# A change to a kernel

A Trainium2 kernel in Tile for eight cores. Each change is traced through the code before it is run; then its result is given, and at the end why.

## The inputs

From the reference program:

~~~python
D_MODEL = 1024
BATCH = 1
SEQ = 2048
DEPTH = 2
PLE_DIM = 256
RET_HEADS = 4
RET_HEAD_DIM = 128
SB_HEADS = 4
SB_HEAD_DIM = 128
RET_WIDTH = RET_HEADS * RET_HEAD_DIM
SB_WIDTH = SB_HEADS * SB_HEAD_DIM
EVEN_WIDTH = RET_WIDTH + SB_WIDTH
EVEN_PROJ = 4 * RET_WIDTH + 4 * SB_WIDTH
RET_CHUNK = 128
SB_BLOCK = 128
ROPE_BASE = 10000.0
RWKV_HEAD_DIM = 64
RWKV_HEADS = D_MODEL // RWKV_HEAD_DIM
DECAY_LORA = 64
ICLR_LORA = 64
VRES_LORA = 32
N_EVEN = (DEPTH + 1) // 2
N_ODD = DEPTH // 2
N_VRES = max(N_ODD - 1, 0)
RMS_EPS = 1e-6
GN_EPS = 1e-5
LNX_EPS = 64e-5
kernel_name = "hybrid_retention_stickbreak_rwkv7_ple"
_drawn_inputs = setup_float32
def setup_float32(seed: int = 0) -> dict:
    key = jax.random.key(0)
    ks = jax.random.split(key, 32)
    nrm = lambda kk, shape, s: jax.random.normal(kk, shape, jnp.float32) * s
    uni = lambda kk, shape: jax.random.uniform(kk, shape, jnp.float32)
    D = D_MODEL
    return {
        "x": nrm(ks[0], (BATCH, SEQ, D), 1.0),
        "p": nrm(ks[1], (DEPTH, BATCH, SEQ, PLE_DIM), 1.0),
        "norm_gain": 1.0 + nrm(ks[2], (DEPTH, D), 0.1),
        "final_gain": 1.0 + nrm(ks[3], (D,), 0.1),
        "ple_proj": nrm(ks[4], (DEPTH, PLE_DIM, D), PLE_DIM ** -0.5),
        "ple_gate": nrm(ks[5], (DEPTH, D, D), D ** -0.5),
        "even_w_in": nrm(ks[6], (N_EVEN, D, EVEN_PROJ), D ** -0.5),
        "even_w_out": nrm(ks[7], (N_EVEN, EVEN_WIDTH, D), EVEN_WIDTH ** -0.5),
        "ret_gn_gain": 1.0 + nrm(ks[8], (N_EVEN, RET_WIDTH), 0.1),
        "odd_mu": uni(ks[9], (N_ODD, 6, D)),
        "odd_w_in": nrm(ks[10], (N_ODD, 4, D, D), D ** -0.5),
        "odd_w_out": nrm(ks[11], (N_ODD, D, D), D ** -0.5),
        "rwkv_w0": -6.0 + 5.0 * uni(ks[12], (N_ODD, D)),
        "rwkv_w1": nrm(ks[13], (N_ODD, D, DECAY_LORA), D ** -0.5),
        "rwkv_w2": nrm(ks[14], (N_ODD, DECAY_LORA, D), 0.1 * DECAY_LORA ** -0.5),
        "rwkv_a0": nrm(ks[15], (N_ODD, D), 0.1),
        "rwkv_a1": nrm(ks[16], (N_ODD, D, ICLR_LORA), D ** -0.5),
        "rwkv_a2": nrm(ks[17], (N_ODD, ICLR_LORA, D), 0.1 * ICLR_LORA ** -0.5),
        "rwkv_v0": 1.0 + nrm(ks[18], (N_VRES, D), 0.1),
        "rwkv_v1": nrm(ks[19], (N_VRES, D, VRES_LORA), D ** -0.5),
        "rwkv_v2": nrm(ks[20], (N_VRES, VRES_LORA, D), 0.1 * VRES_LORA ** -0.5),
        "rwkv_k_k": 0.85 + nrm(ks[21], (N_ODD, D), 0.1),
        "rwkv_k_a": 1.0 + nrm(ks[22], (N_ODD, D), 0.1),
        "rwkv_r_k": nrm(ks[23], (N_ODD, RWKV_HEADS, RWKV_HEAD_DIM), 0.1),
        "rwkv_lnx_gain": 1.0 + nrm(ks[24], (N_ODD, D), 0.1),
        "rwkv_lnx_bias": nrm(ks[25], (N_ODD, D), 0.02),
    }
def setup_float32(seed=0):
    import zlib
    import numpy as np
    out = dict(_drawn_inputs(seed))
    spreads = {}
    factors = {'rwkv_w1': 8.0,
     'rwkv_w2': 8.0,
     'rwkv_a0': 3.966,
     'rwkv_a1': 3.974,
     'rwkv_a2': 4.009,
     'rwkv_lnx_bias': 8.0}
    for name, (base, spread) in spreads.items():
        noise = np.random.default_rng([zlib.crc32(name.encode()), seed]).standard_normal(out[name].shape)
        drawn = base * np.exp(spread * noise) if base else spread * noise
        out[name] = __import__('jax').numpy.asarray(drawn.astype(out[name].dtype))
    for name, factor in factors.items():
        out[name] = (out[name] * factor).astype(out[name].dtype)
    return out
def setup_inputs():
    return {k: jnp.asarray(v).astype(jnp.bfloat16) for k, v in setup_float32(0).items()}
~~~

## The kernel

This version passes the check below. Parts that the changes do not touch are left out, as marked.

~~~python
import numpy as np
import concourse.bass as bass
from concourse import mybir
from contextlib import ExitStack
BF = mybir.dt.bfloat16
F32 = mybir.dt.float32
AF = mybir.ActivationFunctionType
OP = mybir.AluOpType
PSUM = bass.MemoryType.PSUM
G8 = [list(range(8))]
def input_shard_spec():
    return {
# ... lines 13 to 15 left out
def _core_consts():
# ... lines 17 to 39 left out
    qd = np.zeros((8, 128, 128))
# ... lines 41 to 43 left out
        qd[c] = np.exp((128 * p + ar + 1) * lg)[None, :]
    return np.concatenate([out, qd], axis=2).astype(np.float32)
def _shared_consts():
    P = 128
    cols = []
    ident = np.eye(P)
# ... lines 50 to 52 left out
    kk = np.arange(P)
# ... lines 54 to 59 left out
    cols.append(np.ones((P, P)) / 128)
# ... lines 61 to 64 left out
    st = lambda m: np.concatenate([m, m], 0)
    cols.append(st(np.concatenate([strict, -incl], 1)))
    cols.append(st(np.concatenate([strict, incl], 1)))
    i64 = np.eye(64)
    cols.append(st(i64))
# ... lines 70 to 72 left out
    cols.append(st(-lvl(1)))
    cols.append(st(i64 - lvl(1).T))
    for b in (2, 4, 8, 16, 32):
        cols.append(st(i64 - lvl(b)))
    return np.concatenate(cols, 1).astype(np.float32)
def kernel(tc, ins, outs):
    nc = tc.nc
    V, A, Pl, T = nc.vector, nc.scalar, nc.gpsimd, nc.tensor
    import ml_dtypes
    cc_dram = nc.inline_tensor(_core_consts(), name="core_consts")
    sc_dram = nc.inline_tensor(_shared_consts().astype(ml_dtypes.bfloat16), name="shared_consts")
    out = outs[0]
    es = ExitStack()
    def flat(ap, s):
        return ap.rearrange(s)
    with es:
        cst = es.enter_context(tc.sbuf_pool(name="cst", bufs=1))
        wp = es.enter_context(tc.sbuf_pool(name="wp", bufs=1))
        act0 = es.enter_context(tc.sbuf_pool(name="act0", bufs=1))
        def open_pool(stack, name, bufs=1):
            return stack.enter_context(tc.tile_pool(name=name, bufs=bufs, reuse_waits="tile"))
        l0 = ExitStack()
        wm = open_pool(l0, "wm0")
        a0 = open_pool(l0, "a0")
        l0a = ExitStack()
# ... lines 98 to 105 stand in the diff
        x2 = ins["x"]
# ... lines 107 to 114 stand in the diff
        for r, nm in ((8, "rwkv_w0"), (9, "rwkv_a0"), (10, "rwkv_k_k"), (11, "rwkv_k_a"), (13, "rwkv_lnx_bias")):
# ... lines 116 to 122 stand in the diff
            return t
# ... lines 124 to 157 stand in the diff
        nL = sc[:, 384:512]
        bones = sc[:, 512:640]
        bones64 = sc[:, 640:768]
        ones128 = sc[:, 768:896]
        maskA = sc[:, 896:1024]
        maskB = sc[:, 1024:1152]
        I64 = sc[:, 1152:1216]
        nm1 = sc[:, 1216:1280]
        sg1T = sc[:, 1280:1344]
        sgl = [sc[:, 1344 + 64 * k:1408 + 64 * k] for k in range(5)]
        epsr = cst.tile([128, 4], F32, name="epsr")
        V.memset(epsr[:, 0:1], 1e-5)
# ... lines 170 to 177 stand in the diff
        def ps2(dt=F32):
# ... lines 179 to 221 stand in the diff
        rB = a0.tile([128, 8, 640], BF, name="rB", tag="rB")
        def exchange(dst, src):
            with tc.collective(replica_groups=G8, shared_outs=[dst[:]], sems=1) as c:
                (r,) = c.sems
                n = c.remote_dma_broadcast_einops(dst[:], src[:], remote_sem=r, rearrange="R p S f -> S p R f")
                c.wait_inc(r, n, acquire=[dst[:]])
        def nat(q):
            ps = ps2()
            for t in range(2):
                for k in range(8):
                    T.matmul(ps[:, 512 * t:512 * t + 512], lhsT=hn[:, k, 128 * t:128 * t + 128], rhs=W[q][:, k, :], start=(k == 0), stop=(k == 7))
            return ps
        def rope(ps, name):
            o = act.tile([128, 2, 4, 128], BF, name=name, tag="qk")
            t1 = act.tile([128, 2, 4, 128], BF, name="t1", tag="t1")
            t2 = act.tile([128, 2, 4, 128], BF, name="t2", tag="t2")
            x4 = ps[:].rearrange("p (t g f) -> p t g f", t=2, g=8)
            cosv = cc[:, 0:128].rearrange("p (t f) -> p t f", t=2).unsqueeze(2)
            V.tensor_tensor(t1[:].rearrange("p t h (a f) -> p t (h a) f", a=2), x4, cosv.broadcast_to([128, 2, 8, 64]), op=OP.mult)
            x5 = ps[:].rearrange("p (t h a f) -> p t h a f", t=2, h=4, a=2)
            t25 = t2[:].rearrange("p t h (a f) -> p t h a f", a=2)
            for a in range(2):
                sv = cc[:, 256 - 128 * a:384 - 128 * a].rearrange("p (t f) -> p t f", t=2).unsqueeze(2).broadcast_to([128, 2, 4, 64])
                V.tensor_tensor(t25[:, :, :, a, :], x5[:, :, :, 1 - a, :], sv, op=OP.mult)
            V.tensor_tensor(o[:], t1[:], t2[:], op=OP.add)
            return o
        def head_tr(src):
            ps = ps1(BF)
            for h in range(4):
                for t in range(2):
                    T.transpose(ps[:, 256 * h + 128 * t:256 * h + 128 * t + 128], src[:, t, h, :], ident)
            return ps
        def dup(buf, o, n):
            bv = buf[:].rearrange("p (h d) f -> p h d f", d=2)
# ... lines 256 to 273 stand in the diff
            for h in range(4):
                for k in range(8):
                    T.matmul(ps[:, 256 * h:256 * h + 256], lhsT=W[q][:, k, 128 * h:128 * h + 128], rhs=hn[:, k, 0:256], start=(k == 0), stop=(k == 7))
            return ps
        pkb = projT(5, 256, None)
        A.copy(d0(sB, 128, 256), pkb[:].rearrange("p (h f) -> p h f", h=4))
        dup(sB, 128, 256)
        pqb = projT(4, 256, None)
        A.mul(sB[:, :, 0:128], pqb[:].rearrange("p (r f) -> p r f", r=8), 128.0 ** -0.5)
        pvb = nat(6)
# ... lines 284 to 301 stand in the diff
                for t in range(2):
                    o = 512 * l + 256 * k + 128 * t
                    T.transpose(ppt[:, o:o + 128], pn[:, l, t, 128 * k:128 * k + 128], ident)
        pT = act0.tile([128, 2, 2, 258], BF, name="pT")
        A.copy(pT[:, :, :, 0:256].rearrange("p l k t -> p (l k) t"), ppt[:].rearrange("p (l t) -> p l t", l=4))
        pph = ps1()
# ... lines 308 to 323 stand in the diff
        sm = act.tile([128, 8, 2, 128], BF, name="sm", tag="sm")
        retm = cc[:, 384:640].unsqueeze(1).broadcast_to([128, 4, 256])
        for g in range(2):
            ps = ps2()
            for ii in range(4):
                i = 4 * g + ii
                for t in range(2):
                    T.matmul(ps[:, 256 * ii + 128 * t:256 * ii + 128 * t + 128], lhsT=rA[:, i, 128 + 128 * t:256 + 128 * t], rhs=rA[:, i, 0:128], start=True, stop=True)
            V.tensor_tensor(sm[:, 4 * g:4 * g + 4, :, :].rearrange("p i t f -> p i (t f)"), ps[:].rearrange("p (i f) -> p i f", i=4), retm, op=OP.mult)
        pkv = ps2()
        for i in range(7):
            for t in range(2):
                T.matmul(pkv[:, 128 * i:128 * i + 128], lhsT=kd[:, i, t, :], rhs=rA[:, i, 640 + 128 * t:768 + 128 * t], start=(t == 0), stop=(t == 1))
        Sf = act.tile([128, 7, 128], F32, name="Sf")
        for i in range(7):
            if i == 0:
# ... lines 340 to 347 stand in the diff
            for t in range(2):
# ... lines 349 to 371 stand in the diff
        for hf in range(2):
# ... lines 373 to 459 stand in the diff
        l1 = ExitStack()
        a1s = open_pool(l1, "a1s")
        l1a = ExitStack()
        act = open_pool(l1a, "a1a")
        xx = act.tile([128, 8, 256], BF, name="xx")
        V.tensor_tensor(xx[:, :, 1:256], hn1[:, :, 0:255], hn1[:, :, 1:256], op=OP.subtract)
        V.tensor_tensor(xx[:, :, 0:1], hn1[:, :, 256:257], hn1[:, :, 0:1], op=OP.subtract)
        def lerp(pi):
            xs = act.tile([128, 8, 256], BF, name="xs", tag="xs", bufs=2)
            for k in range(8):
                V.tensor_scalar(xs[:, k, :], xx[:, k, :], vt[:, k, 2 + pi:3 + pi], None, op0=OP.mult)
            V.tensor_tensor(xs[:], xs[:], hn1[:, :, 0:256], op=OP.add)
            return xs
# ... lines 473 to 478 left out
        pw = ps1()
        for k in range(8):
            T.matmul(pw[0:64, 0:256], lhsT=lw1[:, k, 0:64], rhs=xw[:, k, :], start=(k == 0), stop=(k == 7))
# ... lines 482 to 484 left out
        pa = ps1()
        for k in range(8):
            T.matmul(pa[0:64, 0:256], lhsT=lw1[:, k, 64:128], rhs=xa[:, k, :], start=(k == 0), stop=(k == 7))
        ta = act.tile([64, 256], BF, name="ta")
        A.copy(ta[:], pa[0:64, 0:256])
        ld = buf("ld", F32, "F1")
        av = buf("av")
        for f in range(0, 8, 4):
            ps = ps2()
            for a in range(4):
                T.matmul(ps[:, 256 * a:256 * a + 256], lhsT=lw2[:, 0, 128 * (f + a):128 * (f + a) + 128], rhs=tw[:], start=True, stop=True)
            for a in range(4):
                A.activation(ld[:, f + a, :], ps[:, 256 * a:256 * a + 256], AF.Sigmoid, bias=vt[:, f + a, 8:9])
            ps = ps2()
# ... lines 499 to 516 left out
        V.tensor_tensor(gc[:].rearrange("p k (n f) -> p k n f", f=64), gcum[:].rearrange("p k (n f) -> p k n f", f=64), scf[:, :, 4:8].unsqueeze(3).broadcast_to([128, 8, 4, 64]), op=OP.subtract)
        V.tensor_copy(scf[:, :, 0:4], gc[:].rearrange("p k (n f) -> p k n f", f=64)[:, :, :, 63])
        V.tensor_copy(sC[:, :, 1280:1288], scf[:])
        V.tensor_tensor(sC[:, :, 1288:1296], scf[:], sC[:, :, 1280:1288], op=OP.subtract)
        gx = ld
        Pl.tensor_tensor(gx[:], gc[:], ld[:], op=OP.subtract)
        def proj1(pi, q):
            xs = lerp(pi)
            r = []
            for hf in range(2):
                ps = ps2()
                for a in range(4):
                    for k in range(8):
                        T.matmul(ps[:, 256 * a:256 * a + 256], lhsT=W1[q, hf][:, k, 128 * a:128 * a + 128], rhs=xs[:, k, :], start=(k == 0), stop=(k == 7))
                r.append(ps)
            return r
        hv = lambda t, hf: t[:, 4 * hf:4 * hf + 4, :]
        p4 = lambda ps: ps[:].rearrange("p (a f) -> p a f", a=4)
        omka = cst.tile([128, 8], F32, name="omka")
        V.tensor_scalar(omka[:], vt[:, :, 11], -1.0, 1.0, op0=OP.mult, op1=OP.add)
        am = buf("am", BF, "am")
        for k in range(8):
            V.tensor_scalar(am[:, k, :], av[:, k, :], vt[:, k, 11:12], omka[:, k:k + 1], op0=OP.mult, op1=OP.add)
        ee = buf("ee", BF, "ee")
        en = buf("en", BF, "en")
        ex = buf("ex", BF, "ex")
        A.activation(ee[:], gc[:], AF.Exp, scale=-cdec)
        A.activation(en[:], gc[:], AF.Exp, scale=cdec)
        A.activation(ex[:], gx[:], AF.Exp, scale=-cdec)
        kp = buf("kp", BF, "kp")
        f1 = act.tile([128, 2, 8, 256], BF, name="f1", tag="F1")
        kkT, ksq = f1[:, 0], f1[:, 1]
        f2 = act.tile([128, 2, 8, 256], BF, name="f2", tag="F2")
# ... lines 550 to 555 stand in the diff
            V.tensor_scalar(kkT[:, k, :], kT[:, k, :], vt[:, k, 10:11], None, op0=OP.mult)
        V.tensor_tensor(ksq, kkT, kkT, op=OP.mult)
        for hf in range(2):
            ps = ps2()
            for a in range(4):
                T.matmul(ps[:, 256 * a:256 * a + 256], lhsT=bones, rhs=ksq[:, 4 * hf + a, :], start=True, stop=True)
            ksm = act.tile([128, 1024], F32, name="ksm", tag="ksm", bufs=1)
            V.tensor_scalar(ksm[:], ps[:], 1e-24, None, op0=OP.max)
            A.activation(ksm[:], ksm[:], AF.Ln, scale=float(2.0 ** 20))
            A.activation(hv(rkn, hf), ksm[:].rearrange("p (a f) -> p a f", a=4), AF.Exp, scale=-0.5, bias=epsr[:, 2:3])
        V.tensor_tensor(kkT, kkT, rkn, op=OP.mult)
        V.tensor_tensor(sC[:, :, 0:256], kkT, ex[:], op=OP.mult)
# ... lines 568 to 570 left out
        for hf, ps in enumerate(proj1(2, 2)):
            A.copy(hv(vT, hf), p4(ps))
        for hf in range(2):
            ptr = ps2(BF)
            for a in range(4):
                for t in range(2):
                    T.transpose(ptr[:, 256 * a + 128 * t:256 * a + 128 * t + 128], vT[:, 4 * hf + a, 128 * t:128 * t + 128], ident)
            A.copy(sC[:, 4 * hf:4 * hf + 4, 1024:1280], ptr[:, 0:1024].rearrange("p (a f) -> p a f", a=4))
        bon = buf("bon", BF, "bon")
        for hf, ps in enumerate(proj1(0, 0)):
            V.tensor_tensor(sC[:, 4 * hf:4 * hf + 4, 256:512], p4(ps), hv(ee, hf), op=OP.mult)
            V.tensor_tensor(hv(bon, hf), p4(ps), hv(kp, hf), op=OP.mult)
        exchange(rC, sC)
        sg1 = buf("sg1", BF, "sg1", a1s)
        for hf, ps in enumerate(proj1(3, 3)):
            A.activation(hv(sg1, hf), p4(ps), AF.Sigmoid)
            V.tensor_tensor(hv(sg1, hf), p4(ps), hv(sg1, hf), op=OP.mult)
        for k in range(8):
            V.tensor_scalar(bon[:, k, :], bon[:, k, :], vt[:, k, 12:13], None, op0=OP.mult)
        bv = buf("bv", BF, "bv", a1s)
        for hf in range(2):
            ps = ps2()
            for a in range(4):
                T.matmul(ps[:, 256 * a:256 * a + 256], lhsT=bones, rhs=bon[:, 4 * hf + a, :], start=True, stop=True)
# ... lines 595 to 602 left out
        wm = open_pool(l1b, "wm1")
# ... lines 604 to 630 left out
        def group(g):
# ... lines 632 to 668 left out
            for ti, off in enumerate((0, 512, 768)):
                for j in range(4):
                    o = 512 * ti + 128 * j
                    src = rC[:, 2 * g + j // 2, off + 128 * (j % 2):off + 128 * (j % 2) + 128]
# ... lines 673 to 717 left out
            pp = ps2()
            pq2 = ps2()
            for (h, j, c) in qs:
                q = hj(h, j)
                rr = slice(64 * c, 64 * c + 64)
                hh = slice(64 * h, 64 * h + 64)
# ... lines 724 to 746 left out
            for j in range(4):
                for c in range(2):
                    n = 8 * g + 2 * j + c
                    o = 64 * (2 * j + c)
                    for h in range(2):
                        hh = slice(64 * h, 64 * h + 64)
# ... lines 753 to 757 left out
            for j in range(4):
                for c in range(2):
                    n = 8 * g + 2 * j + c
                    o = 64 * (4 * c + j)
                    for h in range(2):
                        hh = slice(64 * h, 64 * h + 64)
# ... lines 764 to 814 left out
        for t in range(2):
# ... lines 816 to 838 left out
            with tc.collective(replica_groups=G8, shared_outs=[fa[:]], sems=1) as c:
                (r,) = c.sems
                n_ = c.remote_dma_broadcast_einops(fa[:], fo[:, t, :], remote_sem=r, repeat="R p f -> S p R f")
                c.wait_inc(r, n_, acquire=[fa[:]])
# ... lines 843 to 848 left out
~~~

## The check

Each version is built for the chip and then run in the instruction-level simulator with its race detector on. The run must end, and the outputs must be finite and agree with the reference within bounds. A version can fail by a data race, a semaphore race, a deadlock, NaN or inf, wrong values, a read of memory that it has not written, or a refusal by the build. The simulator fills memory that was never written with NaN and refuses most reads of bytes that still belong to an earlier tile. Tile gives a tile its slot at its first write; tiles of one tag take their slots in the order in which the code first writes them, while other ready work may be reordered; a deadlock over slots is found when the kernel is built. The race detector takes semaphore waits and drains, with what follows from them, as order. Queue order serves between TensorE's matmuls and transposes, except in the row-tile case below; on another engine it does not order a compute instruction's write after an earlier compute instruction's read, whatever the distance. It also counts as data races, when nothing orders them, two engines on one PSUM bank and 32-partition quadrant, reads included; two matmuls from different row tiles of one tiling mode into one bank and quadrant; and two Pool instructions in which different Q7 cores both read or both write the same 16 partitions, the cores being counted from each operand's start partition. A wait on an engine's compute instruction covers its earlier compute instructions. Most reads of SBUF or PSUM bytes last written under another tensor's name are refused, padding included.

## Change 1, to the kernel above

~~~diff
--- before.py
+++ after.py
@@ -98,8 +98,9 @@
         act = open_pool(l0a, "a0a")
         pid = nc.sync.partition_id()
         ms_pre = ExitStack()
-        ms_pre.enter_context(tc.manual_schedule(engines={mybir.EngineType.Activation, mybir.EngineType.SP}))
-        A.preload_act_table_set("natural_log_exp_and_others")
+        ms_pre.enter_context(tc.manual_schedule())
+        sc = cst.tile([128, 1664], BF, name="sc")
+        nc.scalar.dma_start(out=sc[:, 0:128], in_=sc_dram[:, 0:128])
         vr0 = act.tile([2, 1024], BF, name="vr0")
         nc.scalar.dma_start(out=vr0[:], in_=ins["norm_gain"][:, :])
         xn = act.tile([128, 3, 1024], BF, name="xn", tag="xn")
@@ -107,8 +108,8 @@
         nc.sync.dma_start(out=xn[:, 0:2, :], in_=x2[0, bass.ds(pid * 256, 256), :].rearrange("(t p) d -> p t d", p=128))
         prow = (pid * 256 + 2047) % 2048
         nc.sync.dma_start(out=xn[0:1, 2, :], in_=x2[0, bass.ds(prow, 1), :])
-        sc = cst.tile([128, 1664], BF, name="sc")
-        nc.scalar.dma_start(out=sc[:], in_=sc_dram[:, :])
+        nc.scalar.dma_start(out=sc[:, 128:1664], in_=sc_dram[:, 128:1664])
+        A.preload_act_table_set("natural_log_exp_and_others")
         vr = act.tile([16, 1024], BF, name="vr")
         V.memset(vr[:], 0.0)
         Pl.dma_start(out=vr[2:8, :], in_=ins["odd_mu"][0, :, :])
@@ -116,7 +117,7 @@
             Pl.dma_start(out=vr[r:r + 1, :], in_=ins[nm][:, :])
         Pl.dma_start(out=vr[12:13, :], in_=ins["rwkv_r_k"][:, :, :].rearrange("a h n -> a (h n)"))
         Pl.dma_start(out=vr[14:15, 0:128], in_=ins["ret_gn_gain"][:, :])
-        Pl.dma_start(out=vr[15:16, 0:128], in_=ins["rwkv_lnx_gain"][:, :])
+        nc.scalar.dma_start(out=vr[15:16, 0:128], in_=ins["rwkv_lnx_gain"][:, :])
         def load_w(src, tag, n, bufs, eng, pool=None):
             t = (pool or wp).tile([128, 8, n], BF, name=tag, tag=tag, bufs=bufs)
             eng.dma_start(out=t[:], in_=src.rearrange("(k p) f -> p k f", p=128))
@@ -124,34 +125,19 @@
         win = ins["even_w_in"]
         W = {}
         cc = cst.tile([128, 1028], F32, name="cc")
-        order0 = (0, 1, 2, 5, 4, 6, 3, 7)
         pn = act.tile([128, 2, 2, 256], BF, name="pn")
         pnh = act.tile([1, 256], BF, name="pnh")
-        for n, q in enumerate(order0):
+        def load0(q):
             W[q] = load_w(win[0, :, 512 * q:512 * q + 512], "wb", 512, 6, nc.sync)
-            if n == 0:
-                nc.sync.dma_start(out=cc[:], in_=cc_dram[bass.ds(pid, 1), :, :].rearrange("a p f -> p (a f)"))
-            if n == 5:
-                for l in range(2):
-                    nc.sync.dma_start(out=pn[:, l, :, :], in_=ins["p"][l, 0, bass.ds(pid * 256, 256), :].rearrange("(t p) d -> p t d", p=128))
-                nc.sync.dma_start(out=pnh[:], in_=ins["p"][0, 0, bass.ds(prow, 1), :])
-        wout0 = load_w(ins["even_w_out"][0], "wmo", 1024, 1, nc.sync, wm)
-        wgate0 = load_w(ins["ple_gate"][0], "wmg", 1024, 1, nc.sync, wm)
+        load0(1)
+        nc.sync.dma_start(out=cc[:], in_=cc_dram[bass.ds(pid, 1), :, :].rearrange("a p f -> p (a f)"))
+        for q in (0, 2, 5, 4, 6):
+            load0(q)
         wple = []
         def load_ple(l):
             t = wp.tile([128, 2, 1024], BF, name=f"wple{l}", tag=f"wple{l}")
             nc.sync.dma_start(out=t[:], in_=ins["ple_proj"][l].rearrange("(k p) f -> p k f", p=128))
             wple.append(t)
-        load_ple(0)
-        fgb = cst.tile([128, 1024], BF, name="fgb")
-        lw1 = wp.tile([128, 8, 128], BF, name="lw1")
-        nc.sync.dma_start(out=lw1[:, :, 0:64], in_=ins["rwkv_w1"][0].rearrange("(k p) f -> p k f", p=128))
-        nc.sync.dma_start(out=lw1[:, :, 64:128], in_=ins["rwkv_a1"][0].rearrange("(k p) f -> p k f", p=128))
-        lw2 = wp.tile([64, 2, 1024], BF, name="lw2")
-        nc.sync.dma_start(out=lw2[:, 0, :], in_=ins["rwkv_w2"][0])
-        nc.sync.dma_start(out=lw2[:, 1, :], in_=ins["rwkv_a2"][0])
-        load_ple(1)
-        nc.sync.dma_start(out=fgb[:], in_=ins["final_gain"][:].partition_broadcast(128))
         ident = sc[:, 0:128]
         ones = sc[:, 128:256]
         nones = sc[:, 256:384]
@@ -170,8 +156,6 @@
         V.memset(epsr[:, 1:2], 64e-5)
         V.memset(epsr[:, 2:3], float(10.0 * np.log(2.0)))
         V.memset(epsr[:, 3:4], 1e-6)
-        mneg = cst.tile([128, 256], BF, name="mneg")
-        V.tensor_copy(mneg[:], cc[:, 640:896])
         pl0 = ExitStack()
         p2 = pl0.enter_context(tc.tile_pool(name="p2", bufs=3, space=PSUM))
         p1 = pl0.enter_context(tc.tile_pool(name="p1", bufs=2, space=PSUM))
@@ -179,43 +163,54 @@
             return p2.tile([128, 1024 if dt == F32 else 2048], dt, name="ps2", tag="ps2")
         def ps1(dt=F32):
             return p1.tile([128, 512 if dt == F32 else 1024], dt, name="ps1", tag="ps1")
-        xT = a0.tile([128, 8, 258], BF, name="xT")
-        pt = ps2(BF)
-        ptv = pt[:].rearrange("p (k t) -> p k t", k=8)
-        for k in range(8):
-            for t in range(2):
-                T.transpose(ptv[:, k, 128 * t:128 * t + 128], xn[:, t, 128 * k:128 * k + 128], ident)
-        V.tensor_copy(xT[:, :, 0:256], ptv)
-        ph = ps1()
-        for k in range(8):
-            T.matmul(ph[:, k:k + 1], lhsT=xn[0:1, 2, 128 * k:128 * k + 128], rhs=sc[0:1, 0:1], start=True, stop=True)
-        V.tensor_copy(xT[:, :, 256:257], ph[:, 0:8].unsqueeze(2))
+        ss0 = cst.tile([128, 4], F32, name="ss0x")
+        V.memset(ss0[:], 1024.0)
+        sqx = act.tile([128, 3, 1024], BF, name="sqx", tag="sqx")
+        A.activation(sqx[:, 0, :], xn[:, 0, :], AF.Square, accum_out=ss0[:, 0:1])
+        V.scalar_tensor_tensor(sqx[:, 1, :], xn[:, 1, :], 1.0, xn[:, 1, :], op0=OP.mult, op1=OP.mult, accum_out=ss0[:, 1:2])
+        A.activation(sqx[0:1, 2, :], xn[0:1, 2, :], AF.Square, accum_out=ss0[0:1, 2:3])
+        A.activation(ss0[:], ss0[:], AF.Ln, scale=1.0 / 1024, bias=epsr[:, 3:4])
+        A.activation(ss0[:], ss0[:], AF.Exp, scale=-0.5)
         pv = ps1(BF)
         for k in range(8):
             T.transpose(pv[:, 2 * k:2 * k + 2], vr0[:, 128 * k:128 * k + 128], sc[0:2, 0:2])
         vt0 = cst.tile([128, 8, 2], F32, name="vt0")
         V.tensor_copy(vt0[:], pv[:, 0:16].rearrange("p (k v) -> p k v", k=8))
-        def rms_T(src, w, dst, gcol, sq):
-            pss = ps1()
+        for t in range(2):
+            V.tensor_scalar(sqx[:, t, :], xn[:, t, :], ss0[:, t:t + 1], None, op0=OP.mult)
+        A.mul(sqx[0:1, 2, :], xn[0:1, 2, :], ss0[0:1, 2:3])
+        hn = a0.tile([128, 8, 258], BF, name="hn", tag="hn")
+        pt = ps2(BF)
+        ptv = pt[:].rearrange("p (k t) -> p k t", k=8)
+        for t in range(2):
             for k in range(8):
-                T.matmul(pss[:, 0:w], lhsT=ones, rhs=sq[:, k, 0:w], start=(k == 0), stop=(k == 7))
+                T.transpose(ptv[:, k, 128 * t:128 * t + 128], sqx[:, t, 128 * k:128 * k + 128], ident)
+            V.tensor_tensor(hn[:, 0:4, 128 * t:128 * t + 128], ptv[:, 0:4, 128 * t:128 * t + 128], vt0[:, 0:4, 0:1].broadcast_to([128, 4, 128]), op=OP.mult)
+            for k in range(4, 8):
+                A.mul(hn[:, k, 128 * t:128 * t + 128], ptv[:, k, 128 * t:128 * t + 128], vt0[:, k, 0:1])
+        ph = ps1()
+        for k in range(8):
+            T.matmul(ph[:, k:k + 1], lhsT=sqx[0:1, 2, 128 * k:128 * k + 128], rhs=sc[0:1, 0:1], start=True, stop=True)
+        def halo_hn():
+            V.tensor_tensor(hn[:, :, 256:257], ph[:, 0:8].unsqueeze(2), vt0[:, :, 0:1], op=OP.mult)
+        xT = a0.tile([128, 8, 258], BF, name="xT")
+        def raw_xT():
+            pt = ps2(BF)
+            ptv = pt[:].rearrange("p (k t) -> p k t", k=8)
             for k in range(8):
-                V.tensor_scalar(dst[:, k, 0:w], src[:, k, 0:w], vt0[:, k, gcol:gcol + 1], None, op0=OP.mult)
-            ms = act0.tile([128, 260], F32, name="ms", tag="ms")
-            A.activation(ms[:, 0:w], pss[:, 0:w], AF.Ln, scale=1.0 / 1024, bias=epsr[:, 3:4])
-            rstd = act0.tile([128, 260], BF, name="rstd", tag="rstd")
-            A.activation(rstd[:, 0:w], ms[:, 0:w], AF.Exp, scale=-0.5)
-            for k in range(0, 8, 4):
-                V.tensor_tensor(dst[:, k:k + 4, 0:w], dst[:, k:k + 4, 0:w], rstd[:, 0:w].unsqueeze(1).broadcast_to([128, 4, w]), op=OP.mult)
-        sq0 = act.tile([128, 8, 258], BF, name="sq", tag="xn")
-        A.activation(sq0[:, :, 0:257], xT[:, :, 0:257], AF.Square)
-        hn = a0.tile([128, 8, 258], BF, name="hn", tag="hn")
-        rms_T(xT, 257, hn, 0, sq0)
-        pv = ps1(BF)
-        for k in range(8):
-            T.transpose(pv[:, 16 * k:16 * k + 16], vr[:, 128 * k:128 * k + 128], sc[0:16, 0:16])
+                for t in range(2):
+                    T.transpose(ptv[:, k, 128 * t:128 * t + 128], xn[:, t, 128 * k:128 * k + 128], ident)
+            A.copy(xT[:, :, 0:256], ptv)
+            ph = ps1()
+            for k in range(8):
+                T.matmul(ph[:, k:k + 1], lhsT=xn[0:1, 2, 128 * k:128 * k + 128], rhs=sc[0:1, 0:1], start=True, stop=True)
+            V.tensor_copy(xT[:, :, 256:257], ph[:, 0:8].unsqueeze(2))
         vt = cst.tile([128, 8, 16], F32, name="vt")
-        V.tensor_copy(vt[:], pv[:, 0:128].rearrange("p (k v) -> p k v", k=8))
+        def make_vt():
+            pv = ps1(BF)
+            for k in range(8):
+                T.transpose(pv[:, 16 * k:16 * k + 16], vr[:, 128 * k:128 * k + 128], sc[0:16, 0:16])
+            V.tensor_copy(vt[:], pv[:, 0:128].rearrange("p (k v) -> p k v", k=8))
         sA = act.tile([128, 8, 896], BF, name="sA", tag="sA")
         rA = a0.tile([128, 8, 896], BF, name="rA", tag="rA")
         sB = act.tile([128, 8, 640], BF, name="sB", tag="sB")
@@ -256,18 +251,21 @@
             V.tensor_copy(bv[:, :, 1, o:o + n], bv[:, :, 0, o:o + n])
         def d0(buf, o, n):
             return buf[:].rearrange("p (h d) f -> p h d f", d=2)[:, :, 0, o:o + n]
+        kr = rope(nat(1), "kr")
+        load0(3)
         qr = rope(nat(0), "qr")
-        pq = head_tr(qr)
-        A.copy(sA[:, :, 0:128], pq[:].rearrange("p (r f) -> p r f", r=8))
-        kr = rope(nat(1), "kr")
+        load0(7)
         pk = head_tr(kr)
         A.copy(d0(sA, 128, 256), pk[:].rearrange("p (h f) -> p h f", h=4))
         dup(sA, 128, 256)
-        Pl.tensor_copy(d0(sA, 384, 256).rearrange("p h (t f) -> p h t f", t=2), kr[:].rearrange("p t h f -> p h t f"))
-        dup(sA, 384, 256)
+        knv = sA[:].rearrange("p (h d) f -> p h d f", d=2)[:, :, :, 384:640].rearrange("p h d (t f) -> p h d t f", t=2)
+        for d in range(2):
+            Pl.tensor_copy(knv[:, :, d], kr[:].rearrange("p t h f -> p h t f"))
         pva = nat(2)
+        pq = head_tr(qr)
         A.copy(d0(sA, 640, 256).rearrange("p h (t f) -> p h t f", t=2), pva[:].rearrange("p (t h f) -> p h t f", t=2, h=4))
         dup(sA, 640, 256)
+        A.copy(sA[:, :, 0:128], pq[:].rearrange("p (r f) -> p r f", r=8))
         exchange(rA, sA)
         def projT(q, w, evac):
             ps = ps2()
@@ -284,18 +282,28 @@
         A.copy(d0(sB, 384, 256).rearrange("p h (t f) -> p h t f", t=2), pvb[:].rearrange("p (t h f) -> p h t f", t=2, h=4))
         dup(sB, 384, 256)
         exchange(rB, sB)
+        fence = cst.tile([1, 8], BF, name="fence")
+        nc.sync.dma_start(out=fence[:], in_=rB[0:1, 0, 0:8])
+        wout0 = load_w(ins["even_w_out"][0], "wmo", 1024, 1, nc.sync, wm)
+        wgate0 = load_w(ins["ple_gate"][0], "wmg", 1024, 1, nc.sync, wm)
+        load_ple(0)
+        halo_hn()
+        raw_xT()
+        make_vt()
+        mneg = cst.tile([128, 256], BF, name="mneg")
+        V.tensor_copy(mneg[:], cc[:, 640:896])
         sg0 = a0.tile([128, 8, 258], BF, name="sg0", tag="sg0")
-        for qi, q in enumerate((3, 7)):
-            for hh in range(2):
-                ps = ps2()
-                psv = ps[:].rearrange("p (a f) -> p a f", a=2)
-                for a in range(2):
-                    h = 2 * hh + a
-                    for k in range(8):
-                        T.matmul(psv[:, a, 0:257], lhsT=W[q][:, k, 128 * h:128 * h + 128], rhs=hn[:, k, 0:257], start=(k == 0), stop=(k == 7))
-                f = 4 * qi + 2 * hh
-                A.activation(sg0[:, f:f + 2, 0:257], psv[:, :, 0:257], AF.Sigmoid)
-                V.tensor_tensor(sg0[:, f:f + 2, 0:257], psv[:, :, 0:257], sg0[:, f:f + 2, 0:257], op=OP.mult)
+        def gate0(qi, hh):
+            q = (3, 7)[qi]
+            ps = ps2()
+            psv = ps[:].rearrange("p (a f) -> p a f", a=2)
+            for a in range(2):
+                h = 2 * hh + a
+                for k in range(8):
+                    T.matmul(psv[:, a, 0:257], lhsT=W[q][:, k, 128 * h:128 * h + 128], rhs=hn[:, k, 0:257], start=(k == 0), stop=(k == 7))
+            f = 4 * qi + 2 * hh
+            A.activation(sg0[:, f:f + 2, 0:257], psv[:, :, 0:257], AF.Sigmoid)
+            V.tensor_tensor(sg0[:, f:f + 2, 0:257], psv[:, :, 0:257], sg0[:, f:f + 2, 0:257], op=OP.mult)
         ppt = ps1(BF)
         for l in range(2):
             for k in range(2):
@@ -308,16 +316,18 @@
         for k in range(2):
             T.matmul(pph[:, k:k + 1], lhsT=pnh[0:1, 128 * k:128 * k + 128], rhs=sc[0:1, 0:1], start=True, stop=True)
         V.tensor_copy(pT[:, 0, :, 256:257], pph[:, 0:2].unsqueeze(2))
+        gate0(0, 0)
+        gate0(0, 1)
         l0a.close()
-        A.preload_act_table_set("natural_log_exp_and_others")
         l0b = ExitStack()
         act = open_pool(l0b, "a0b")
         sb = open_pool(l0b, "sb0", 2)
-        s2 = a0.tile([128, 8, 2, 130], BF, name="s2")
-        r2 = a0.tile([128, 8, 2, 130], BF, name="r2")
-        V.memset(s2[:], 0.0)
-        qd = act.tile([128, 8, 128], BF, name="qd", tag="qd")
-        Pl.tensor_tensor(qd[:], rA[:, :, 0:128], cc[:, 900:1028].unsqueeze(1).broadcast_to([128, 8, 128]), op=OP.mult)
+        sR = a0.tile([128, 8, 130], BF, name="sR")
+        rR = a0.tile([128, 8, 130], BF, name="rR")
+        sS = a0.tile([128, 8, 130], BF, name="sS")
+        rS = a0.tile([128, 8, 130], BF, name="rS")
+        V.memset(sR[:], 0.0)
+        V.memset(sS[:], 0.0)
         kd = act.tile([128, 8, 2, 128], BF, name="kd")
         for t in range(2):
             V.tensor_scalar(kd[:, :, t, :], rA[:, :, 384 + 128 * t:512 + 128 * t], cc[:, 896 + t:897 + t], None, op0=OP.mult)
@@ -340,8 +350,13 @@
                 V.tensor_copy(Sf[:, 0, :], pkv[:, 0:128])
             else:
                 V.scalar_tensor_tensor(Sf[:, i, :], Sf[:, i - 1, :], cc[:, 898:899], pkv[:, 128 * i:128 * i + 128], op0=OP.mult, op1=OP.add)
+        gate0(1, 0)
         Sb = act.tile([128, 7, 128], BF, name="Sb")
-        Pl.tensor_copy(Sb[:], Sf[:])
+        A.copy(Sb[:], Sf[:])
+        qd = act.tile([128, 8, 128], BF, name="qd", tag="qd")
+        V.tensor_tensor(qd[:], rA[:, :, 0:128], cc[:, 900:1028].unsqueeze(1).broadcast_to([128, 8, 128]), op=OP.mult)
+        gate0(1, 1)
+        A.preload_act_table_set("natural_log_exp_and_others")
         po = ps2()
         for i in range(8):
             o = po[:, 128 * i:128 * i + 128]
@@ -349,23 +364,6 @@
                 T.matmul(o, lhsT=rA[:, i, 640 + 128 * t:768 + 128 * t], rhs=sm[:, i, t, :], start=(t == 0), stop=(t == 1 and i == 0))
             if i > 0:
                 T.matmul(o, lhsT=Sb[:, i - 1, :], rhs=qd[:, i, :], start=False, stop=True)
-        o16 = act.tile([128, 1024], BF, name="o16", tag="o16")
-        A.copy(o16[:], po[:])
-        pm = ps2()
-        for a in range(2):
-            T.matmul(pm[:, 512 * a:512 * a + 512], lhsT=ones128, rhs=o16[:, 512 * a:512 * a + 512], start=True, stop=True)
-        od = act.tile([128, 1024], BF, name="od")
-        V.tensor_tensor(od[:], o16[:], pm[:], op=OP.subtract)
-        osq = act.tile([128, 1024], BF, name="osq", tag="o16")
-        A.activation(osq[:], od[:], AF.Square)
-        pvv = ps2()
-        for a in range(2):
-            T.matmul(pvv[:, 512 * a:512 * a + 512], lhsT=ones128, rhs=osq[:, 512 * a:512 * a + 512], start=True, stop=True)
-        orl = act.tile([128, 1024], F32, name="orl", tag="sm")
-        A.activation(orl[:], pvv[:], AF.Ln, bias=epsr[:, 0:1])
-        orr = act.tile([128, 1024], BF, name="orr", tag="qd")
-        A.activation(orr[:], orl[:], AF.Exp, scale=-0.5)
-        V.scalar_tensor_tensor(s2[:, :, 0, 0:128], od[:].rearrange("p (i f) -> p i f", i=8), vt[:, 0, 14:15], orr[:].rearrange("p (i f) -> p i f", i=8), op0=OP.mult, op1=OP.mult)
         zero = cst.tile([128, 512], BF, name="zero")
         V.memset(zero[:], 0.0)
         oacc = [ps1(), ps1()]
@@ -373,87 +371,173 @@
             T.matmul(oacc[hf][:], lhsT=zero[:, 0:128], rhs=zero[:], start=True, stop=False, skip_group_check=True)
         R = act.tile([128, 2, 512], BF, name="R")
         V.memset(R[:], 0.0)
-        for J in range(7, -1, -1):
-            for hf in (1, 0):
-                i0 = max(J, 4 * hf)
-                i1 = 4 * hf + 4
-                if i0 >= i1:
-                    continue
-                n = (i1 - i0) * 128
-                c0 = (i0 - 4 * hf) * 128
-                z = ps2()
-                zv = z[:].rearrange("p (b q) -> p b q", b=2)
-                diag = i0 == J
+        tasks = [(J, hf) for J in range(7, -1, -1) for hf in (1, 0) if max(J, 4 * hf) < 4 * hf + 4]
+        st = {}
+        def dims(k):
+            J, hf = tasks[k]
+            i0 = max(J, 4 * hf)
+            return J, hf, i0, 4 * hf + 4, (4 * hf + 4 - i0) * 128, (i0 - 4 * hf) * 128
+        def s_z(k):
+            J, hf, i0, i1, n, c0 = dims(k)
+            z = ps2()
+            zv = z[:].rearrange("p (b q) -> p b q", b=2)
+            for b in (1, 0):
+                T.matmul(zv[:, b, 0:n], lhsT=rB[:, J, 128 + 128 * b:256 + 128 * b], rhs=rB[:, i0:i1, 0:128], start=True, stop=False, skip_group_check=True)
+                if i0 == J:
+                    T.matmul(zv[:, b, 0:128], lhsT=ident, rhs=mneg[:, 128 * b:128 * b + 128], start=False, stop=False, skip_group_check=True)
+            st[k] = [zv, None, None, None]
+        def s_min(k):
+            n = dims(k)[4]
+            e1 = sb.tile([128, 2, 512], F32, name="e1", tag="e1")
+            V.tensor_scalar(e1[:, :, 0:n], st[k][0][:, :, 0:n], 40.0, None, op0=OP.min)
+            st[k][1] = e1
+        def s_ln(k):
+            n = dims(k)[4]
+            e1 = st[k][1]
+            A.activation(e1[:, :, 0:n], e1[:, :, 0:n], AF.Exp)
+            A.activation(e1[:, :, 0:n], e1[:, :, 0:n], AF.Ln, bias=1.0)
+        def s_max(k):
+            n = dims(k)[4]
+            sp = sb.tile([128, 2, 512], BF, name="sp", tag="sp", bufs=3)
+            V.tensor_tensor(sp[:, :, 0:n], st[k][1][:, :, 0:n], st[k][0][:, :, 0:n], op=OP.max)
+            st[k][2] = sp
+        def s_mm2(k):
+            J, hf, i0, i1, n, c0 = dims(k)
+            zv, sp = st[k][0], st[k][2]
+            for b in (1, 0):
+                T.matmul(zv[:, b, 0:n], lhsT=nL, rhs=sp[:, b, 0:n], start=False, stop=False, skip_group_check=True)
+                if b == 0:
+                    T.matmul(zv[:, b, 0:n], lhsT=nones, rhs=sp[:, 1, 0:n], start=False, stop=False, skip_group_check=True)
+            for b in (1, 0):
+                T.matmul(zv[:, b, 0:n], lhsT=nones, rhs=R[:, hf, c0:c0 + n], start=False, stop=True, skip_group_check=True)
+            if J > 0:
                 for b in (1, 0):
-                    T.matmul(zv[:, b, 0:n], lhsT=rB[:, J, 128 + 128 * b:256 + 128 * b], rhs=rB[:, i0:i1, 0:128], start=True, stop=False, skip_group_check=True)
-                    if diag:
-                        T.matmul(zv[:, b, 0:128], lhsT=ident, rhs=mneg[:, 128 * b:128 * b + 128], start=False, stop=False, skip_group_check=True)
-                zz = zv[:, :, 0:n]
-                e1 = sb.tile([128, 2, 512], F32, name="e1", tag="e1")
-                V.tensor_scalar(e1[:, :, 0:n], zz, 40.0, None, op0=OP.min)
-                A.activation(e1[:, :, 0:n], e1[:, :, 0:n], AF.Exp)
-                A.activation(e1[:, :, 0:n], e1[:, :, 0:n], AF.Ln, bias=1.0)
-                sp = sb.tile([128, 2, 512], BF, name="sp", tag="sp")
-                V.tensor_tensor(sp[:, :, 0:n], e1[:, :, 0:n], zz, op=OP.max)
-                for b in (1, 0):
-                    T.matmul(zv[:, b, 0:n], lhsT=nones, rhs=R[:, hf, c0:c0 + n], start=False, stop=False, skip_group_check=True)
-                    if b == 0:
-                        T.matmul(zv[:, b, 0:n], lhsT=nones, rhs=sp[:, 1, 0:n], start=False, stop=False, skip_group_check=True)
-                    T.matmul(zv[:, b, 0:n], lhsT=nL, rhs=sp[:, b, 0:n], start=False, stop=True, skip_group_check=True)
-                w = sb.tile([128, 2, 512], BF, name="w", tag="w")
-                A.activation(w[:, :, 0:n], zz, AF.Exp)
-                if J > 0:
-                    for b in (1, 0):
-                        Pl.tensor_tensor(R[:, hf, c0:c0 + n], R[:, hf, c0:c0 + n], sp[:, b, 0:n], op=OP.add)
-                for b in (1, 0):
-                    T.matmul(oacc[hf][:, c0:c0 + n], lhsT=rB[:, J, 384 + 128 * b:512 + 128 * b], rhs=w[:, b, 0:n], start=False, stop=(J == 0 and b == 0) or (J == 4 * hf and b == 0 and J == 0), skip_group_check=True)
-        for hf in range(2):
-            V.tensor_copy(s2[:, 4 * hf:4 * hf + 4, 1, 0:128], oacc[hf][:].rearrange("p (i f) -> p i f", i=4))
-        V.tensor_copy(s2[:, 1:8, :, 128:129], s2[:, 0:7, :, 127:128])
-        r2v, s2v = r2[:].rearrange("p r k f -> p r (k f)"), s2[:].rearrange("p r k f -> p r (k f)")
-        with tc.collective(replica_groups=G8, shared_outs=[r2v], sems=1) as c:
-            (r,) = c.sems
-            n_ = c.remote_dma_broadcast_einops(r2v, s2v, remote_sem=r, rearrange="R p S f -> S p R f")
-            c.wait_inc(r, n_, acquire=[r2v])
+                    Pl.tensor_tensor(R[:, hf, c0:c0 + n], R[:, hf, c0:c0 + n], sp[:, b, 0:n], op=OP.add)
+        def s_w(k):
+            n = dims(k)[4]
+            w = sb.tile([128, 2, 512], BF, name="w", tag="w")
+            A.activation(w[:, :, 0:n], st[k][0][:, :, 0:n], AF.Exp)
+            st[k][3] = w
+        def s_av(k):
+            J, hf, i0, i1, n, c0 = dims(k)
+            w = st[k][3]
+            for b in (1, 0):
+                T.matmul(oacc[hf][:, c0:c0 + n], lhsT=rB[:, J, 384 + 128 * b:512 + 128 * b], rhs=w[:, b, 0:n], start=False, stop=(J == 0 and b == 0), skip_group_check=True)
+            del st[k]
+        W1 = {}
+        owin = ins["odd_w_in"]
+        def load1(q, hf):
+            W1[q, hf] = load_w(owin[0, q, :, 512 * hf:512 * hf + 512], "wb", 512, 6, nc.sync)
+        lw1 = wp.tile([128, 8, 128], BF, name="lw1")
+        nc.sync.dma_start(out=lw1[:, :, 0:64], in_=ins["rwkv_w1"][0].rearrange("(k p) f -> p k f", p=128))
+        nc.sync.dma_start(out=lw1[:, :, 64:128], in_=ins["rwkv_a1"][0].rearrange("(k p) f -> p k f", p=128))
+        lw2 = wp.tile([64, 2, 1024], BF, name="lw2")
+        nc.sync.dma_start(out=lw2[:, 0, :], in_=ins["rwkv_w2"][0])
+        nc.sync.dma_start(out=lw2[:, 1, :], in_=ins["rwkv_a2"][0])
+        for q, hf in ((1, 0), (1, 1), (2, 0), (2, 1)):
+            load1(q, hf)
+        o16 = act.tile([128, 1024], BF, name="o16", tag="o16")
+        A.copy(o16[:], po[:])
+        s_z(0)
+        pm = ps2()
+        for a in range(2):
+            T.matmul(pm[:, 512 * a:512 * a + 512], lhsT=ones128, rhs=o16[:, 512 * a:512 * a + 512], start=True, stop=True)
+        s_min(0)
+        s_ln(0)
+        od = act.tile([128, 1024], BF, name="od")
+        V.tensor_tensor(od[:], o16[:], pm[:], op=OP.subtract)
+        osq = act.tile([128, 1024], BF, name="osq", tag="o16")
+        V.tensor_tensor(osq[:], od[:], od[:], op=OP.mult)
+        pvv = ps2()
+        for a in range(2):
+            T.matmul(pvv[:, 512 * a:512 * a + 512], lhsT=ones128, rhs=osq[:, 512 * a:512 * a + 512], start=True, stop=True)
+        s_max(0)
+        s_z(1)
+        s_min(1)
+        orl = act.tile([128, 1024], F32, name="orl", tag="sm")
+        A.activation(orl[:], pvv[:], AF.Ln, bias=epsr[:, 0:1])
+        orr = act.tile([128, 1024], BF, name="orr", tag="qd")
+        A.activation(orr[:], orl[:], AF.Exp, scale=-0.5)
+        NT = len(tasks)
+        for k in range(NT):
+            if k + 2 < NT:
+                s_z(k + 2)
+            s_mm2(k)
+            if k > 0:
+                s_av(k - 1)
+            if k + 2 < NT:
+                s_min(k + 2)
+            if k + 1 < NT:
+                s_ln(k + 1)
+                s_max(k + 1)
+            s_w(k)
+            if k == 1:
+                V.scalar_tensor_tensor(sR[:, :, 0:128], od[:].rearrange("p (i f) -> p i f", i=8), vt[:, 0, 14:15], orr[:].rearrange("p (i f) -> p i f", i=8), op0=OP.mult, op1=OP.mult)
+                V.tensor_copy(sR[:, 1:8, 128:129], sR[:, 0:7, 127:128])
+                exchange(rR, sR)
+        s_av(NT - 1)
+        V.tensor_copy(sS[:, 4:8, 0:128], oacc[1][:].rearrange("p (i f) -> p i f", i=4))
+        A.copy(sS[:, 0:4, 0:128], oacc[0][:].rearrange("p (i f) -> p i f", i=4))
+        V.tensor_copy(sS[:, 1:8, 128:129], sS[:, 0:7, 127:128])
+        exchange(rS, sS)
         l0b.close()
         l0c = ExitStack()
         act = open_pool(l0c, "a0c")
         mx = act.tile([128, 8, 258], BF, name="mx", tag="mx")
-        for kind in range(2):
+        def mix(kind, r2):
+            rv2 = r2[:].rearrange("p (h q) f -> p h q f", q=2)
             for pp in range(2):
-                src = r2[:].rearrange("p (h q) k f -> p h q k f", q=2)[:, :, pp, kind, 0:128]
-                V.tensor_tensor(mx[:, 4 * kind:4 * kind + 4, 128 * pp:128 * pp + 128], src, sg0[:, 4 * kind:4 * kind + 4, 128 * pp:128 * pp + 128], op=OP.mult)
-            srch = r2[:].rearrange("p (h q) k f -> p h q k f", q=2)[:, :, 1, kind, 128:129]
-            V.tensor_tensor(mx[:, 4 * kind:4 * kind + 4, 256:257], srch, sg0[:, 4 * kind:4 * kind + 4, 256:257], op=OP.mult)
-        h1 = act.tile([128, 8, 258], F32, name="h1", tag="h1")
+                V.tensor_tensor(mx[:, 4 * kind:4 * kind + 4, 128 * pp:128 * pp + 128], rv2[:, :, pp, 0:128], sg0[:, 4 * kind:4 * kind + 4, 128 * pp:128 * pp + 128], op=OP.mult)
+            V.tensor_tensor(mx[:, 4 * kind:4 * kind + 4, 256:257], rv2[:, :, 1, 128:129], sg0[:, 4 * kind:4 * kind + 4, 256:257], op=OP.mult)
+        h1p = act.tile([128, 8, 258], F32, name="h1p", tag="h1p")
         h1b = act.tile([128, 8, 258], BF, name="h1b", tag="h1b")
-        def pairT(w, rhs, kk, wd, f):
+        ple = act.tile([128, 8, 258], BF, name="ple", tag="ple")
+        def pairT(w, rhs, ks, wd, f):
             ps = ps2()
             psv = ps[:].rearrange("p (a f) -> p a f", a=2)
             for a in range(2):
-                for k in range(kk):
-                    T.matmul(psv[:, a, 0:wd], lhsT=w[:, k, 128 * (f + a):128 * (f + a) + 128], rhs=rhs(k), start=(k == 0), stop=(k == kk - 1))
+                for n, k in enumerate(ks):
+                    T.matmul(psv[:, a, 0:wd], lhsT=w[:, k, 128 * (f + a):128 * (f + a) + 128], rhs=rhs(k), start=(n == 0), stop=(n == len(ks) - 1))
             return psv
+        mix(0, rR)
         for f in range(0, 8, 2):
-            psv = pairT(wout0, lambda k: mx[:, k, 0:257], 8, 257, f)
-            V.tensor_tensor(h1[:, f:f + 2, 0:257], psv[:, :, 0:257], xT[:, f:f + 2, 0:257], op=OP.add)
-            A.copy(h1b[:, f:f + 2, 0:257], h1[:, f:f + 2, 0:257])
+            psv = pairT(wout0, lambda k: mx[:, k, 0:257], range(0, 4), 257, f)
+            V.tensor_tensor(h1p[:, f:f + 2, 0:257], psv[:, :, 0:257], xT[:, f:f + 2, 0:257], op=OP.add)
+            psp = pairT(wple[0], lambda k: pT[:, 0, k, 0:257], range(2), 257, f)
+            A.copy(ple[:, f:f + 2, 0:257], psp[:, :, 0:257])
+        A.preload_act_table_set("sigmoid_and_others")
+        mix(1, rS)
+        nc.sync.dma_start(out=fence[:], in_=rS[0:1, 0, 0:8])
+        load1(0, 0)
+        load1(0, 1)
+        load_ple(1)
+        fgb = cst.tile([128, 1024], BF, name="fgb")
+        nc.sync.dma_start(out=fgb[:], in_=ins["final_gain"][:].partition_broadcast(128))
+        for f in range(0, 8, 2):
+            psv = pairT(wout0, lambda k: mx[:, k, 0:257], range(4, 8), 257, f)
+            V.tensor_tensor(h1b[:, f:f + 2, 0:257], psv[:, :, 0:257], h1p[:, f:f + 2, 0:257], op=OP.add)
         sgg = act.tile([128, 8, 258], BF, name="sgg", tag="sgg")
-        h2 = act0.tile([128, 8, 258], F32, name="h2", tag="h2")
+        h2 = act0.tile([128, 8, 258], BF, name="h2", tag="h2")
         sq1 = act.tile([128, 8, 258], BF, name="sq", tag="sq")
+        hn1 = act0.tile([128, 8, 258], BF, name="hn1", tag="hn1")
+        pss = ps1()
         for f in range(0, 8, 2):
-            psv = pairT(wgate0, lambda k: h1b[:, k, 0:257], 8, 257, f)
+            psv = pairT(wgate0, lambda k: h1b[:, k, 0:257], range(8), 257, f)
             A.activation(sgg[:, f:f + 2, 0:257], psv[:, :, 0:257], AF.Sigmoid)
-            psp = pairT(wple[0], lambda k: pT[:, 0, k, 0:257], 2, 257, f)
-            V.tensor_tensor(sgg[:, f:f + 2, 0:257], psp[:, :, 0:257], sgg[:, f:f + 2, 0:257], op=OP.mult)
-            Pl.tensor_tensor(h2[:, f:f + 2, 0:257], h1[:, f:f + 2, 0:257], sgg[:, f:f + 2, 0:257], op=OP.add)
+            V.tensor_tensor(sgg[:, f:f + 2, 0:257], ple[:, f:f + 2, 0:257], sgg[:, f:f + 2, 0:257], op=OP.mult)
+            V.tensor_tensor(h2[:, f:f + 2, 0:257], h1b[:, f:f + 2, 0:257], sgg[:, f:f + 2, 0:257], op=OP.add)
             A.activation(sq1[:, f:f + 2, 0:257], h2[:, f:f + 2, 0:257], AF.Square)
-        W1 = {}
-        owin = ins["odd_w_in"]
-        for n, (q, hf) in enumerate([(1, 0), (1, 1), (2, 0), (2, 1), (0, 0), (0, 1), (3, 0), (3, 1)]):
-            W1[q, hf] = load_w(owin[0, q, :, 512 * hf:512 * hf + 512], "wb", 512, 6, nc.sync)
-        hn1 = act0.tile([128, 8, 258], BF, name="hn1", tag="hn1")
-        rms_T(h2, 257, hn1, 1, sq1)
+            for k in (f, f + 1):
+                V.tensor_scalar(hn1[:, k, 0:257], h2[:, k, 0:257], vt0[:, k, 1:2], None, op0=OP.mult)
+        for k in range(8):
+            T.matmul(pss[:, 0:257], lhsT=ones, rhs=sq1[:, k, 0:257], start=(k == 0), stop=(k == 7))
+        ms = act0.tile([128, 260], F32, name="ms", tag="ms")
+        A.preload_act_table_set("natural_log_exp_and_others")
+        A.activation(ms[:, 0:257], pss[:, 0:257], AF.Ln, scale=1.0 / 1024, bias=epsr[:, 3:4])
+        rstd = act0.tile([128, 260], BF, name="rstd", tag="rstd")
+        A.activation(rstd[:, 0:257], ms[:, 0:257], AF.Exp, scale=-0.5)
+        for k in range(0, 8, 4):
+            V.tensor_tensor(hn1[:, k:k + 4, 0:257], hn1[:, k:k + 4, 0:257], rstd[:, 0:257].unsqueeze(1).broadcast_to([128, 4, 257]), op=OP.mult)
         V.tensor_scalar(hn1[:, :, 256:257], hn1[:, :, 256:257], cc[:, 899:900], None, op0=OP.mult)
         l0c.close()
         l0.close()
@@ -550,6 +634,8 @@
         kT, rkn = f2[:, 0], f2[:, 1]
         for hf, ps in enumerate(proj1(1, 1)):
             A.copy(hv(kT, hf), p4(ps))
+        load1(3, 0)
+        load1(3, 1)
         V.tensor_tensor(kp[:], kT, am[:], op=OP.mult)
         V.tensor_tensor(sC[:, :, 768:1024], kp[:], en[:], op=OP.mult)
         for k in range(8):
~~~

### Trace

1. Hunks in order.
   - Preamble: `manual_schedule` widens to all engines; `sc` is loaded in two column ranges, 0:128 and 128:1664, and the table preload moves.
   - `vr` row 15 now comes by the Activation queue.
   - Load hunk: `order0` and its loop are replaced by `load0`; `wout0`, `wgate0`, `lw1`, `lw2`, `load_ple` and `fgb` leave this place.
   - `mneg` moves later.
   - Norm hunk: RMS is taken on natural-layout rows in `ss0` and `sqx`; `hn` is made from `pt`, its halo column later from `ph`; `raw_xT` and `make_vt` become functions.
   - Projection hunk: K before Q, loads of W[3] and W[7] in between, `sA` filled in another order.
   - After `exchange(rB, sB)`: `fence`, weight loads, the deferred functions, `gate0`.
   - `s2`/`r2` split into `sR`, `rR`, `sS`, `rS`.
   - Attention loop pipelined over 12 tasks; odd weights loaded earlier, tag `wb`.
   - Output mix split in two halves, `ple`, `h1p`, bf16 `h2`; `load1(3, *)` after `proj1(1, 1)`.

2. `sc`: does any reader come before its columns arrive? `sc[:, 0:128]` serves `ident` and the small identity slices; the remainder is written by `nc.scalar.dma_start(out=sc[:, 128:1664], ...)` in the same tile name before `ones` and the others are read. 128 + 1536 = 1664, so every column is written. Tile tracks both writes.

3. `vr`: `V.memset(vr[:], 0.0)` precedes all row DMAs in the text, and the row-15 DMA on another queue is still a tracked write of the same tile. Rows 0 and 1 keep zero. Closed by the memset.

4. The load hunk removes these lines:
   `nc.sync.dma_start(out=pn[:, l, :, :], in_=ins["p"][l, 0, bass.ds(pid * 256, 256), :]...)`
   and `nc.sync.dma_start(out=pnh[:], in_=ins["p"][0, 0, bass.ds(prow, 1), :])`.
   The tiles `pn` and `pnh` are still created there. The added lines are `load0(1)`, the `cc` load, and `load0(q)` for 0, 2, 5, 4, 6. Are `pn` and `pnh` loaded somewhere else? The new side of this hunk counts 19 lines as its header says, and none loads `pn` or `pnh`. The post-`rB` hunk, 28 lines as its header says, holds `fence`, `wout0`, `wgate0`, `load_ple(0)`, `halo_hn()`, `raw_xT()`, `make_vt()`, `mneg`, `sg0`, `gate0`, then `ppt = ps1(BF)`. No load there either. From line 98 to the reads, every original line is printed or in a diff hunk; the left-out parts lie before kernel entry or from line 473 on.

5. The readers remain. `T.transpose(ppt[:, o:o + 128], pn[:, l, t, 128 * k:128 * k + 128], ident)` runs for l, k, t in 0..1: the first trip reads `pn[:, 0, 0, 0:128]`, a middle one `pn[:, 0, 1, 128:256]`, the last `pn[:, 1, 1, 128:256]`. All eight reads touch bytes that no instruction wrote under the name `pn`. `T.matmul(pph[:, k:k + 1], lhsT=pnh[0:1, ...], ...)` reads `pnh` likewise, also with no writer. Tile gives a tile its slot at its first write, and here that write does not exist. The reads are unconditional.

6. Does something fail before those transposes? First PSUM tag `ps1`, two slots: `pv` takes one, `ph` the other until `halo_hn()`. `pk` follows the release of `pv`; `pq` then needs a slot while `ph` is held. Slots come from a free pool, so `pq` can take `pk`'s after `A.copy(d0(sA, 128, 256), pk...)`, an ACT instruction issued ahead of the `pva` copy and not dependent on `pq`. No cycle follows on that basis.

7. Tag `wb`, six slots: 1, 0, 2, 5, 4, 6 fill them. `load0(3)` waits for the readers of W[1], `load0(7)` for those of W[0]; both sets of matmuls stand earlier in the text. The four `load1` calls then take slots of 2, 5, 4, 6, whose readers precede `exchange(rB, sB)`. `load1(0, *)` can follow the gates' reads of 3 and 7. `load1(3, *)` stands after `proj1(1, 1)` has issued its reads. No wait points forward.

8. Norm: `V.memset(ss0[:], 1024.0)` supplies the lanes that the one-row square does not write, so `Ln` sees written, positive values. `sqx[0:1, 2, :]` is written before its single-row reads. `hn[:, :, 256:257]` is written by `halo_hn()` before the first `gate0` reads columns 0:257; `projT` and `nat` stop at 256. The Pool copies into `sA` and from `kr` touch SBUF only.

9. Attention, tag `ps2` with three slots: `po`, z0 and `pm` fill them; `pvv` follows `A.copy(o16[:], po[:])`, z1 follows the last read of `pm` by `od`. At k = 0, z2 follows the ACT read of `pvv`. At k = 5, z7 needs z4's slot, released by `s_w(4)` of the trip before. At k = 11, the last, no z is made. `e1` has two slots: `s_min(k + 2)` follows `s_max(k)`. `R` is read by `s_mm2` before the Pool adds in the same call, and the next J reads the sum after.

10. Exchanges: `sR` and `sS` are memset over all 130 columns, so columns 128 of rank 0 and 129 are written. `rR` is read by `mix(0, rR)` after `exchange`, whose `c.wait_inc(..., acquire=[dst[:]])` covers it. The end of the `manual_schedule` scope is not printed; nothing here rests on it.

11. Ranking. The only certain fault is the lost loads of `pn` and `pnh`: the first use is the `ppt` transposes, before the attention and before any output, on every schedule. A build complaint about a tile with no writer is a smaller possibility. The forecast is a read of memory never written.

Verdict before the run: it reads memory that it has not written, or goes out of bounds (chance of passing: 3 in 100).

### Result

The version was refused by the build.

~~~text
ValueError: Not enough space for pool "a0a" with 48.5 kb per partition, max_allocated=0 in MemoryType.SB. There was 46.5 kb per partition left
Pool allocated at kernel.py:106
~~~

## Trying a fix

The message says pool `a0a` needs 48.5 kb per partition where 46.5 kb are left. Its tiles, in kb: `vr0` 2, `xn` 6, `vr` 2, `pn` 2, `pnh` 0.5, `sqx` 6, `sA` 14, `sB` 10, and tags `qk`, `t1`, `t2` 2 each: 48.5. The change's `sqx` line set it off; the old square shared tag `xn`, so the pool held 42.5. `xn` cannot be shared now, because `raw_xT` reads it late. The repair must save 2 kb. `sB` is first written after the `ph` matmuls, the last reads of `sqx`, and is rewritten in all 640 columns before it is sent, so `sqx` takes tag `sB`. A sequel the build had not reached is step 4's lost loads of `pn` and `pnh`; they go back on the SP queue behind the weights.

~~~diff
--- before.py
+++ after.py
@@ -134,4 +134,7 @@
         for q in (0, 2, 5, 4, 6):
             load0(q)
+        for l in range(2):
+            nc.sync.dma_start(out=pn[:, l, :, :], in_=ins["p"][l, 0, bass.ds(pid * 256, 256), :].rearrange("(t p) d -> p t d", p=128))
+        nc.sync.dma_start(out=pnh[:], in_=ins["p"][0, 0, bass.ds(prow, 1), :])
         wple = []
         def load_ple(l):
@@ -166,5 +169,5 @@
         ss0 = cst.tile([128, 4], F32, name="ss0x")
         V.memset(ss0[:], 1024.0)
-        sqx = act.tile([128, 3, 1024], BF, name="sqx", tag="sqx")
+        sqx = act.tile([128, 3, 1024], BF, name="sqx", tag="sB")
         A.activation(sqx[:, 0, :], xn[:, 0, :], AF.Square, accum_out=ss0[:, 0:1])
         V.scalar_tensor_tensor(sqx[:, 1, :], xn[:, 1, :], 1.0, xn[:, 1, :], op0=OP.mult, op1=OP.mult, accum_out=ss0[:, 1:2])
~~~

The shared slot is 10 kb, so `a0a` falls to 42.5 kb of 46.5. The later `a0b` and `sb0` together come to 39.25 kb and `a0c` to about 28.2 kb, which also fit. The first write of `sB` waits for matmuls that stand earlier, so no cycle arises. `pn` and `pnh` gain writers before their reads. What remains is the risk of a fault in the pipelined attention, or in left-out lines that meet the bf16 `h2` or the wider manual schedule. Chance of passing: 73 in 100.

The patched version passed the check.

The run confirms that both hunks together build and pass; the patched version was not run on a chip. The patch cures the overflow for the check. It gives up the separate slot that the change gave `sqx`: the first write of `sB` now waits for the last reads of `sqx`, which stand earlier. Tag `sA` would have served too, being first written after them. Neither hunk was run alone, so no run shows what the lost loads would have caused.

## Why change 1 failed

The rule is the message's: a pool must fit in what the other open pools leave. The SBUF page of the Trainium skill leaves about 208 KiB per partition, 212992 bytes. The printed tiles of the other open pools take, in bytes:
- `cst` 11680
- `wp` 63488
- `act0` 11880
- `wm0` 32768
- `a0` 45280

At most 47896 remain; the space reported is a little lower, partly from padding.

Before the change the squares shared `xn`'s slot, which kept the pool small. Narrowing `h2` to bf16 freed 4128 bytes, less than the 6144 that `sqx` added. `pn` and `pnh` count although nothing writes them.

The rule for the second defect, which no run reached, is that bytes on which the output depends must be written before they are read.

On a chip. The build refuses this version, so no program exists and nothing reaches a chip.

On a chip. The build refuses this version, so no program exists and nothing reaches a chip.

The trace in hindsight. Step 8 reached `sqx` but asked only whether its bytes were written before use. It never asked what `tag="sqx"` costs; no step added up a pool. The removed line `sq0 = act.tile([128, 8, 258], BF, name="sq", tag="xn")` showed the sharing that was lost. The printed shapes give 49664 bytes for the pool against at most 47896, enough to foresee the refusal without any left-out line.

The ranking in step 11 was also wrong: it called the lost loads "the only certain fault", while the build stops before any read. The only build refusal weighed there was a complaint about a tile with no writer.

Steps 4 and 5 found a genuine second defect in the code: `pn` and `pnh` are read with no load left. Its failure was never run, since the build refused first. The patched version does not have it, because it restores both loads after the `load0` loop.

To carry over. When a change enlarges a pool, as by giving a scratch tile its own tag in place of one it shared, add up that pool in bytes and compare it with what the other open pools leave of the 208 KiB, before ranking any run-time fault first.
